# Expert weight streaming regrouped: gate tail and up projection in one transfer, down projection in one transfer except for the last expert, with the semaphores and the PE group loop adapted

A Trainium2 kernel in raw Bass, reviewed for correctness before it was run.

## The reference

~~~python
import math
import jax, jax.numpy as jnp
from jax import lax
import numpy as np
D_MODEL = 1024
BATCH = 1
SEQ = 256
DEPTH = 2
N_HEADS = 16
QK_NOPE_DIM = 64
QK_ROPE_DIM = 32
QK_DIM = QK_NOPE_DIM + QK_ROPE_DIM
V_HEAD_DIM = 64
Q_LORA_RANK = 384
KV_LORA_RANK = 256
ROPE_THETA = 10000.0
Q_BLOCK = 128
HYENA_WIDTH = 1024
HYENA_ORDER = 2
SHORT_CONV_WIDTH = 3
FILTER_EMB_DIM = 33
FILTER_HIDDEN = 64
DECAY_TARGET = 1e-2
FAST_DECAY_PCT = 0.3
SLOW_DECAY_PCT = 1.5
N_EXPERTS = 16
EC_CAPACITY_FACTOR = 2
EXPERT_FF = 1408
N_BRANCHES = 2
RMS_EPS = 1e-6
COL_Q = 0
COL_KV = COL_Q + Q_LORA_RANK
COL_KROPE = COL_KV + KV_LORA_RANK
COL_HYENA = COL_KROPE + QK_ROPE_DIM
COL_GATE = COL_HYENA + (HYENA_ORDER + 1) * HYENA_WIDTH
IN_COLS = COL_GATE + N_BRANCHES * D_MODEL
kernel_name = "hybrid_mla_hyena_ec_moe_encoder"
def rms_norm(x, w):
    xf = x.astype(jnp.float32)
    y = xf * lax.rsqrt(jnp.mean(xf * xf, axis=-1, keepdims=True) + RMS_EPS)
    return y.astype(x.dtype) * w
def rope_tables(S):
    pos = jnp.arange(S, dtype=jnp.float32)
    inv_freq = ROPE_THETA ** (-jnp.arange(0, QK_ROPE_DIM, 2, dtype=jnp.float32) / QK_ROPE_DIM)
    ang = pos[:, None] * inv_freq[None, :]
    return jnp.cos(ang), jnp.sin(ang)
def apply_rope(t, cos, sin):
    half = QK_ROPE_DIM // 2
    t1, t2 = t[..., :half], t[..., half:]
    c = cos[None, :, None, :].astype(t.dtype)
    s = sin[None, :, None, :].astype(t.dtype)
    return jnp.concatenate([t1 * c - t2 * s, t1 * s + t2 * c], axis=-1)
def block_attention(q, k, v):
    B, S, H, _ = q.shape
    nb = S // Q_BLOCK
    scale = QK_DIM ** -0.5
    qb = q.reshape(B, nb, Q_BLOCK, H, QK_DIM).transpose(1, 0, 2, 3, 4)
    def one_block(q_blk):
        s = jnp.einsum('bqhd,bkhd->bhqk', q_blk, k).astype(jnp.float32) * scale
        p = jax.nn.softmax(s, axis=-1).astype(v.dtype)
        return jnp.einsum('bhqk,bkhd->bqhd', p, v)
    o = lax.map(one_block, qb)
    return o.transpose(1, 0, 2, 3, 4).reshape(B, S, H * V_HEAD_DIM)
def mla_branch(q_lat, kv_lat, k_rope, cos, sin, q_a_norm_w, w_q_b, kv_a_norm_w, w_kv_b, q_norm_w, k_norm_w):
    B, S, _ = q_lat.shape
    q = (rms_norm(q_lat, q_a_norm_w) @ w_q_b).reshape(B, S, N_HEADS, QK_DIM)
    kv = (rms_norm(kv_lat, kv_a_norm_w) @ w_kv_b).reshape(B, S, N_HEADS, QK_NOPE_DIM + V_HEAD_DIM)
    k_nope, v = kv[..., :QK_NOPE_DIM], kv[..., QK_NOPE_DIM:]
    k_rope_h = jnp.broadcast_to(k_rope[:, :, None, :], (B, S, N_HEADS, QK_ROPE_DIM))
    k = jnp.concatenate([k_nope, k_rope_h], axis=-1)
    q = rms_norm(q, q_norm_w)
    k = rms_norm(k, k_norm_w)
    q = jnp.concatenate([q[..., :QK_NOPE_DIM], apply_rope(q[..., QK_NOPE_DIM:], cos, sin)], axis=-1)
    k = jnp.concatenate([k[..., :QK_NOPE_DIM], apply_rope(k[..., QK_NOPE_DIM:], cos, sin)], axis=-1)
    return block_attention(q, k, v)
def hyena_positional_features(L):
    pos = jnp.arange(L, dtype=jnp.float32)
    t = pos / L
    bands = (FILTER_EMB_DIM - 1) // 2
    f = jnp.linspace(1e-4, bands - 1, bands, dtype=jnp.float32)
    w = 2.0 * math.pi * t[:, None] * f[None, :]
    feats = jnp.concatenate([t[:, None], jnp.cos(w), jnp.sin(w)], axis=-1)
    tau = jnp.abs(pos - (L // 2)) / max(L // 2, 1)
    return feats, tau
def implicit_filters(feats, tau, w1, b1, fr1, w2, b2, fr2, w3):
    f32 = jnp.float32
    h = jnp.sin(fr1.astype(f32) * (feats @ w1.astype(f32) + b1.astype(f32)))
    h = jnp.sin(fr2.astype(f32) * (h @ w2.astype(f32) + b2.astype(f32)))
    h = (h @ w3.astype(f32)).reshape(feats.shape[0], HYENA_ORDER, HYENA_WIDTH)
    max_decay = math.log(DECAY_TARGET) / FAST_DECAY_PCT
    min_decay = math.log(DECAY_TARGET) / SLOW_DECAY_PCT
    deltas = jnp.linspace(min_decay, max_decay, HYENA_WIDTH, dtype=f32)
    h = h * jnp.exp(-tau[:, None, None] * jnp.abs(deltas))[:, None, :] if False else h * jnp.exp(-tau[:, None, None] * jnp.abs(deltas)[None, None, :])
    return h / jnp.sum(jnp.abs(h), axis=0, keepdims=True)
def long_conv(z, h_spec, skip):
    L = z.shape[1]
    Z = jnp.fft.rfft(z.astype(jnp.float32), n=2 * L, axis=1)
    y = jnp.fft.irfft(Z * h_spec[None], n=2 * L, axis=1)[:, L // 2: L // 2 + L]
    return y.astype(z.dtype) + z * skip
def short_conv(u, w, b):
    S = u.shape[1]
    pad = SHORT_CONV_WIDTH // 2
    up = jnp.pad(u, ((0, 0), (pad, pad), (0, 0)))
    out = b
    for j in range(SHORT_CONV_WIDTH):
        out = out + up[:, j:j + S] * w[j]
    return out
def hyena_branch(u_cols, feats, tau, conv_w, conv_b, fw1, fb1, ff1, fw2, fb2, ff2, fw3, skip):
    S = u_cols.shape[1]
    u = short_conv(u_cols, conv_w, conv_b)
    parts = jnp.split(u, HYENA_ORDER + 1, axis=-1)
    h = implicit_filters(feats, tau, fw1, fb1, ff1, fw2, fb2, ff2, fw3)
    h_spec = jnp.fft.rfft(h, n=2 * S, axis=0)
    z = parts[0]
    for n in range(HYENA_ORDER):
        z = parts[n + 1] * long_conv(z, h_spec[:, n], skip[n])
    return z
def expert_choice_ffn(h, router_w, wg, wu, wd):
    B, S, D = h.shape
    C = max(1, EC_CAPACITY_FACTOR * S // N_EXPERTS)
    aff = jax.nn.softmax((h @ router_w).astype(jnp.float32), axis=-1)
    gate, idx = lax.top_k(jnp.swapaxes(aff, 1, 2), C)
    flat_idx = idx.reshape(B, N_EXPERTS * C)
    xs = jnp.take_along_axis(h, flat_idx[..., None], axis=1).reshape(B, N_EXPERTS, C, D)
    a = jnp.einsum('becd,edf->becf', xs, wg)
    u = jnp.einsum('becd,edf->becf', xs, wu)
    o = jnp.einsum('becf,efd->becd', jax.nn.silu(a) * u, wd) * gate[..., None].astype(h.dtype)
    o = o.reshape(B, N_EXPERTS * C, D)
    return jax.vmap(lambda oi, ii: jnp.zeros((S, D), h.dtype).at[ii].add(oi))(o, flat_idx)
def setup_inputs(seed: int = 0) -> dict:
    key = jax.random.key(seed)
    ks = jax.random.split(key, 32)
    def nrm(k, shape, scale):
        return jax.random.normal(k, shape, jnp.float32) * scale
    L = DEPTH
    return {
        "x": nrm(ks[0], (BATCH, SEQ, D_MODEL), 1.0),
        "norm1_w": 1.0 + nrm(ks[1], (L, D_MODEL), 0.02),
        "w_in": nrm(ks[2], (L, D_MODEL, IN_COLS), D_MODEL ** -0.5),
        "q_a_norm_w": 1.0 + nrm(ks[3], (L, Q_LORA_RANK), 0.02),
        "w_q_b": nrm(ks[4], (L, Q_LORA_RANK, N_HEADS * QK_DIM), Q_LORA_RANK ** -0.5),
        "kv_a_norm_w": 1.0 + nrm(ks[5], (L, KV_LORA_RANK), 0.02),
        "w_kv_b": nrm(ks[6], (L, KV_LORA_RANK, N_HEADS * (QK_NOPE_DIM + V_HEAD_DIM)), KV_LORA_RANK ** -0.5),
        "q_norm_w": 1.0 + nrm(ks[7], (L, QK_DIM), 0.02),
        "k_norm_w": 1.0 + nrm(ks[8], (L, QK_DIM), 0.02),
        "short_conv_w": nrm(ks[9], (L, SHORT_CONV_WIDTH, (HYENA_ORDER + 1) * HYENA_WIDTH), SHORT_CONV_WIDTH ** -0.5),
        "short_conv_b": nrm(ks[10], (L, (HYENA_ORDER + 1) * HYENA_WIDTH), 0.02),
        "filt_w1": nrm(ks[11], (L, FILTER_EMB_DIM, FILTER_HIDDEN), FILTER_EMB_DIM ** -0.5),
        "filt_b1": nrm(ks[12], (L, FILTER_HIDDEN), 0.1),
        "filt_freq1": 1.0 + nrm(ks[13], (L, FILTER_HIDDEN), 0.02),
        "filt_w2": nrm(ks[14], (L, FILTER_HIDDEN, FILTER_HIDDEN), FILTER_HIDDEN ** -0.5),
        "filt_b2": nrm(ks[15], (L, FILTER_HIDDEN), 0.1),
        "filt_freq2": 1.0 + nrm(ks[16], (L, FILTER_HIDDEN), 0.02),
        "filt_w3": nrm(ks[17], (L, FILTER_HIDDEN, HYENA_ORDER * HYENA_WIDTH), FILTER_HIDDEN ** -0.5),
        "filt_skip": nrm(ks[18], (L, HYENA_ORDER, HYENA_WIDTH), 0.5),
        "w_attn_branch": nrm(ks[19], (L, N_HEADS * V_HEAD_DIM, D_MODEL), (N_HEADS * V_HEAD_DIM) ** -0.5),
        "w_hyena_branch": nrm(ks[20], (L, HYENA_WIDTH, D_MODEL), HYENA_WIDTH ** -0.5),
        "w_out": nrm(ks[21], (L, D_MODEL, D_MODEL), D_MODEL ** -0.5),
        "norm2_w": 1.0 + nrm(ks[22], (L, D_MODEL), 0.02),
        "router_w": nrm(ks[23], (L, D_MODEL, N_EXPERTS), D_MODEL ** -0.5),
        "expert_w_gate": nrm(ks[24], (L, N_EXPERTS, D_MODEL, EXPERT_FF), D_MODEL ** -0.5),
        "expert_w_up": nrm(ks[25], (L, N_EXPERTS, D_MODEL, EXPERT_FF), D_MODEL ** -0.5),
        "expert_w_down": nrm(ks[26], (L, N_EXPERTS, EXPERT_FF, D_MODEL), EXPERT_FF ** -0.5),
    }
def reference(x, norm1_w, w_in, q_a_norm_w, w_q_b, kv_a_norm_w, w_kv_b, q_norm_w, k_norm_w,
              short_conv_w, short_conv_b, filt_w1, filt_b1, filt_freq1, filt_w2, filt_b2, filt_freq2,
              filt_w3, filt_skip, w_attn_branch, w_hyena_branch, w_out, norm2_w, router_w,
              expert_w_gate, expert_w_up, expert_w_down):
    B, S, D = x.shape
    cos, sin = rope_tables(S)
    feats, tau = hyena_positional_features(S)
    for l in range(DEPTH):
        xn = rms_norm(x, norm1_w[l])
        cols = xn @ w_in[l]
        attn = mla_branch(cols[..., COL_Q:COL_KV], cols[..., COL_KV:COL_KROPE],
                          cols[..., COL_KROPE:COL_HYENA], cos, sin,
                          q_a_norm_w[l], w_q_b[l], kv_a_norm_w[l], w_kv_b[l], q_norm_w[l], k_norm_w[l])
        hy = hyena_branch(cols[..., COL_HYENA:COL_GATE], feats, tau, short_conv_w[l], short_conv_b[l],
                          filt_w1[l], filt_b1[l], filt_freq1[l], filt_w2[l], filt_b2[l], filt_freq2[l],
                          filt_w3[l], filt_skip[l])
        gates = jax.nn.sigmoid(cols[..., COL_GATE:].astype(jnp.float32)).astype(x.dtype)
        gates = gates.reshape(B, S, N_BRANCHES, D)
        merged = gates[:, :, 0] * (attn @ w_attn_branch[l]) + gates[:, :, 1] * (hy @ w_hyena_branch[l])
        x = x + merged @ w_out[l]
        x = x + expert_choice_ffn(rms_norm(x, norm2_w[l]), router_w[l],
                                  expert_w_gate[l], expert_w_up[l], expert_w_down[l])
    return x
_drawn_inputs = setup_inputs
def setup_inputs(seed=0):
    import zlib
    import numpy as np
    out = dict(_drawn_inputs(seed))
    spreads = {}
    factors = {'norm1_w': 3.684,
     'q_a_norm_w': 8.0,
     'kv_a_norm_w': 8.0,
     'q_norm_w': 8.0,
     'k_norm_w': 7.042,
     'short_conv_b': 4.441,
     'filt_b1': 3.136,
     'filt_freq1': 8.0,
     'filt_freq2': 8.0,
     'norm2_w': 8.0}
    for name, (base, spread) in spreads.items():
        noise = np.random.default_rng([zlib.crc32(name.encode()), seed]).standard_normal(out[name].shape)
        drawn = base * np.exp(spread * noise) if base else spread * noise
        out[name] = __import__('jax').numpy.asarray(drawn.astype(out[name].dtype))
    for name, factor in factors.items():
        out[name] = (out[name] * factor).astype(out[name].dtype)
    return out
~~~

## The kernel before

This version passed the check below.

Parts that the change does not touch are left out, as marked.

~~~python
from contextlib import ExitStack
import concourse.bass as bass
from concourse import mybir
F32 = mybir.dt.float32
ALU = mybir.AluOpType
ACT = mybir.ActivationFunctionType
AX = mybir.AxisListType
ds = bass.ds
P = 128
D, S, DEPTH = 1024, 256, 2
SB, DB = S // P, D // P
NH, NOPE, ROPE, VD = 16, 64, 32, 64
QK = NOPE + ROPE
HALF = ROPE // 2
QR, KVR = 384, 256
LAT = QR + ROPE + KVR
QB, KVB = QR // P, KVR // P
E, FF = 16, 1408
CAP = 2 * S // E
GROUP = P // CAP
NG = E // GROUP
CT = P // CAP
FB = 3
FT = FB * P
NF_TILES = FF // P
TILES = [[FB * j + b for j in range(CT) if FB * j + b < NF_TILES] for b in range(FB)]
QW = [min(FT, FF - FT * j) for j in range(CT)]
ROWS_LAST = CAP * len(TILES[FB - 1])
NF = 384
HW = 512
EPS = 1e-6
FREE = 1
X_FREE = 3
UNIT = DB * 512
NU, RING = 17, 5
UNIT0 = 2048
SLOT = DB * FF
M2AT = DB * LAT
IA = 6
A_COLS = IA * FF
SPARE = NF_TILES * D + A_COLS - 12 * 1024 - DB * S - 3072
# ... lines 42 to 45 left out
UNITS_IN_SLOT = [sum(unit_slot(n) == s for n in range(NU)) for s in range(RING)]
C_ID, C_F, C_IF = 0, 128, 128 + SB * NF
C_COS = C_IF + 3 * S
C_SIN = C_COS + SB * HALF
C_IOTA = C_SIN + SB * HALF
C_ONES = C_IOTA + P
C_FEAT = C_ONES + 1
C_EPS = C_FEAT + S
C_SUM = C_EPS + 1
C_N = C_SUM + E
KSC = QR + KVR
TWO_PI = 6.283185307179586
TWO_PI_PARTS = (6.28125, 0.0019350051879882812, 3.0199159795074593e-07)
ROUND = 12582912.0
PI_BELOW = 3.1415925
V_N1, V_QA, V_KVA = 0, DB, DB + QB
V_CW = V_KVA + KVB
V_CB = V_CW + 3 * 24
V_SKIP = V_CB + 24
V_FB1 = V_SKIP + 16
V_N = V_FB1 + 4
W_N2, W_RT = 0, DB
EP = 32
W_N = DB + DB * EP
def build(nc, x_in, vecs, fvecs, qkw_in, consts_in, decay_in, w_lat, w_q_b, units_in,
          filt12, filt3, w_gate, w_up, w_down, out):
    with ExitStack() as ctx:
        def sb(name, cols):
            return ctx.enter_context(nc.sbuf_tensor(name, [P, cols], F32))
        def sem(name):
            return ctx.enter_context(nc.semaphore(name))
        ring = sb("ring", 2 * SLOT)
        region = sb("region", 12 * 1024 + SPARE + DB * S + 3072)
        R = region[:, 0:12 * 1024]
        aT_t = region[:, 12 * 1024 + SPARE:12 * 1024 + SPARE + DB * S]
        W = region[:, 12 * 1024 + SPARE + DB * S:12 * 1024 + SPARE + DB * S + 3072]
        xt = sb("x", SB * D)
        xnT_t = sb("xnT", DB * S)
        uT_t = sb("uT", 24 * S)
        cst = sb("consts", C_N)
        vec = sb("vec", V_N)
        fvec = sb("fvec", W_N)
        qkw = sb("qkw", 2 * QK)
        small = sb("small", 340)
        ps_t = ctx.enter_context(nc.psum_tensor("ps", [P, 8, 512], F32))
# ... lines 91 to 159 left out
        hsum, hinv, hskip = small[:, 288:304], small[:, 304:320], small[:, 320:336]
        krB = uT_t[:, 2600:2664].rearrange("p (b t c) -> p b t c", b=SB, t=2)
        qsq_rows = uT_t[:, 3072:6144].rearrange("p (r c) -> p r c", c=QK)
        ksq_rows = aT_t[:, :].rearrange("p (r c) -> p r c", c=NOPE)
        pos_flat = uT_t[:, 5440:5440 + SB * E]
        sg_early = ring[:, 0:UNIT0].rearrange("p (i c) -> p i c", i=4)
        m1 = ring[:, 0:M2AT].rearrange("p (i c) -> p i c", i=DB)
        m2 = ring[:, M2AT:M2AT + QB * NH * QK].rearrange("p (i c) -> p i c", i=QB)
        def unit(n):
            a = UNIT0 + unit_slot(n) * UNIT
            return ring[:, a:a + UNIT]
        def unit8(n):
            return unit(n).rearrange("p (i c) -> p i c", i=DB)
        wkv = unit(0).rearrange("p (i c) -> p i c", i=KVB)
        wg_a = (ring[:, 0:A_COLS], region[:, NF_TILES * D:NF_TILES * D + A_COLS])
        wg_b = ring[:, A_COLS:SLOT]
        wg = [[a[:, i * FF:(i + 1) * FF] for i in range(IA)] + [wg_b[:, i * FF:(i + 1) * FF] for i in range(DB - IA)]
              for a in wg_a]
        wu = [ring[:, SLOT + i * FF:SLOT + (i + 1) * FF] for i in range(DB)]
        wd = R[:, 0:NF_TILES * D].rearrange("p (r d) -> p r d", r=NF_TILES)
        names = """one_dve x_in consts_in vec_in fvec_in qkw_in filt_in decay_in wqb_in wgb_in wu_in out_done
        norm1_rms xn_ready xnT_psum xnT_dve xnT_act lat_psum lat_rms lat_ready latT_psum latT_dve latT_act
        filt_psum arg_dve sin_act q_psum q_act kv_psum kv_dve ksq_act qkss_dve qkrms_act qw_pool kw_pool rqk_dve qkr_pool qkw_scaled qk_ready
        proj_psum conv_act conv_dve
        qkT_psum qkT_act score_psum max_dve exp_act p_dve pT_psum pT_dve pv_psum oT_act
        f3_psum h_dve habs_act habs_pool dft_psum hsum_psum spec_dve swap_act
        zT_psum z_act zf_psum prod_dve shift_act yf_dve y_psum post_dve
        gate_psum branch_psum sig_act merged_dve
        wout_psum xmid_dve norm2_rms xn2_act xn2T_psum xn2T_dve xn2T_act lgT_psum lgT_dve lg_psum lmax_dve lexp_act
        aff_dve affT_psum pos_dve pos_psum
        pick_dve xs_psum xs_dve gsel_dve gselT_psum gselT_act gate_a gate_done up_done sil_act hid_dve hT_psum hT_dve
        o_psum o_act o_dve y2_psum x_dve""".split()
        s = {n: sem(n) for n in names}
        wlat_in = [sem(f"wlat_in{k}") for k in range(2)]
        wd_in = [sem(f"wd_in{b}") for b in range(3)]
        wga_in = [sem(f"wga_in{i}") for i in range(2)]
        unit_in = [sem(f"unit_in{i}") for i in range(RING)]
        block = ctx.enter_context(nc.Block())
        @block.sync
        def _(sp):
            sp.dma_start(x3, x_in.rearrange("a (b p) d -> p (a b) d", p=P)).then_inc(s["x_in"], 16)
            sp.dma_start(cst[:, :], consts_in).then_inc(s["consts_in"], 16)
            for L in range(DEPTH):
                def unit_is_used(n):
                    if n == 0:
                        sp.wait_ge(s["kv_psum"], (L + 1) * 8)
                    elif n < 7:
                        sp.wait_ge(s["proj_psum"], L * 24 + 4 * n)
                    elif n < 15 and (n - 7) % 4 < 2:
                        sp.wait_ge(s["gate_psum"], L * 8 + (4 if n < 11 else 8))
                    elif n < 15:
                        sp.wait_ge(s["branch_psum"], L * 8 + (4 if n < 11 else 8))
                    else:
                        sp.wait_ge(s["wout_psum"], L * 4 + 2 * (n - 14))
                sp.wait_ge(s["post_dve"], L * 4 + FREE)
                sp.dma_start(vec[:, :], vecs[L]).then_inc(s["vec_in"], 16)
                sp.dma_start(qkw[:, :], qkw_in[ds(L, 1), :].to_broadcast([P, 2 * QK])).then_inc(s["qkw_in"], 16)
                sp.wait_ge(s["gate_done"], L * E + FREE)
                for k in range(2):
                    cols = slice(M2AT // 2 * k, M2AT // 2 * (k + 1))
                    sp.dma_start(ring[:, cols], w_lat[L, :, cols]).then_inc(wlat_in[k], 16)
                sp.wait_ge(s["up_done"], L * E + FREE)
                sp.dma_start(unit(1), units_in[L, 1]).then_inc(unit_in[unit_slot(1)], 16)
                sp.dma_start(m2, w_q_b[L].rearrange("(i p) c -> p i c", p=P)).then_inc(s["wqb_in"], 16)
                sp.dma_start(unit(0), units_in[L, 0]).then_inc(unit_in[unit_slot(0)], 16)
                sp.wait_ge(s["xs_dve"], L * NG + FREE)
                sp.dma_start(fvec[:, :], fvecs[L]).then_inc(s["fvec_in"], 16)
                def load_gate_a(e):
                    sp.dma_start(wg_a[e % 2], w_gate[L * E + e, :, 0:A_COLS]).then_inc(wga_in[e % 2], 16)
                def load_gate_b(e):
                    sp.dma_start(wg_b, w_gate[L * E + e, :, A_COLS:SLOT]).then_inc(s["wgb_in"], 16)
                def load_up(e):
                    sp.dma_start(ring[:, SLOT:2 * SLOT], w_up[L * E + e]).then_inc(s["wu_in"], 16)
                def load_down(e):
                    for b in range(FB):
                        cols = slice(CT * D * b, CT * D * b + len(TILES[b]) * D)
                        sp.dma_start(R[:, cols], w_down[L * E + e, :, cols]).then_inc(wd_in[b], 16)
                for n in range(2, NU):
                    if n == 3:
                        sp.wait_ge(s["q_psum"], (L + 1) * 6)
                    if n == NU - 1:
                        sp.wait_ge(s["post_dve"], (L + 1) * 4 + FREE)
                        load_down(0)
                    if n >= RING:
                        unit_is_used(n - RING)
                    sp.dma_start(unit(n), units_in[L, n]).then_inc(unit_in[unit_slot(n)], 16)
                unit_is_used(15)
                load_gate_a(0)
                load_gate_b(0)
                unit_is_used(16)
                load_up(0)
                sp.wait_ge(s["lgT_psum"], L + 1)
                sp.wait_ge(s["norm2_rms"], L + 1)
                load_gate_a(1)
                for e in range(1, E):
                    sp.wait_ge(s["gate_done"], L * E + e + FREE)
                    load_gate_b(e)
                    sp.wait_ge(s["up_done"], L * E + e + FREE)
                    load_up(e)
                    sp.wait_ge(s["o_psum"], L * E + e + FREE)
                    load_down(e)
                    if e < E - 1:
                        sp.wait_ge(s["gate_a"], L * E + e)
                        load_gate_a(e + 1)
            sp.wait_ge(s["x_dve"], DEPTH * E * 4 + X_FREE)
            sp.dma_start(out.rearrange("a (b p) d -> p (a b) d", p=P), x3).then_inc(s["out_done"], 16)
            sp.wait_ge(s["out_done"], 16)
        @block.gpsimd
        def _(pool):
            for L in range(DEPTH):
                pool.wait_ge(s["qkw_scaled"], L + 1)
                for b in range(SB):
                    pool.wait_ge(s["q_act"], L * 6 + 3 * (b + 1))
                    nc.gpsimd.tensor_tensor(
                        q4[:, b], q4[:, b], qkw[:, 0:QK].unsqueeze(1).to_broadcast([P, NH, QK]),
                        ALU.mult).then_inc(s["qw_pool"], 1)
                for b in range(SB):
                    pool.wait_ge(s["ksq_act"], L * 2 + b + 1)
                    nc.gpsimd.tensor_tensor(
                        k4[:, b, :, 0:NOPE], k4[:, b, :, 0:NOPE],
                        qkw[:, QK:QK + NOPE].unsqueeze(1).to_broadcast([P, NH, NOPE]),
                        ALU.mult).then_inc(s["kw_pool"], 1)
                pool.drain()
# ... lines 283 to 295 left out
        def _(pe):
            mm = nc.tensor.matmul
            tp = nc.tensor.transpose
            for n in ("gate_done", "up_done", "o_psum"):
                pe.sem_inc(s[n], FREE)
            for L in range(DEPTH):
                pe.wait_ge(s["consts_in"], 16)
                pe.wait_ge(s["xn_ready"], L + 1)
                for b in range(4):
# ... lines 305 to 310 left out
                for t in range(SB):
                    for i in range(DB):
                        if t == 0 and i % 4 == 0:
                            pe.wait_ge(wlat_in[i // 4], 16 * (L + 1))
                        mm(bank(3 + 2 * t, QR + ROPE), xnT[:, i, t * P:(t + 1) * P], m1[:, i, 0:QR + ROPE],
# ... lines 316 to 342 left out
                for i in range(5):
                    c0 = i * P if i < QB else QR + ROPE + (i - QB) * P
                    for t in range(SB):
                        m = tp(bank(2 + i // 2, P, (i % 2) * S + t * P), lat[:, t, c0:c0 + P], ident)
                    if i % 2 or i == 4:
                        m.then_inc(s["latT_psum"], 1)
                pe.wait_ge(s["consts_in"], 16)
                pe.wait_ge(s["filt_in"], 48 * (L + 1))
                mm(bank(7, S), w12[0:33, 0:P], cst[0:33, C_FEAT:C_FEAT + S],
                   start=True, stop=True).then_inc(s["filt_psum"], 1)
                pe.wait_ge(s["wqb_in"], 16 * (L + 1))
                pe.wait_ge(s["latT_dve"], 2 * (L + 1))
                pe.wait_ge(s["latT_act"], L + 1)
                for g in range(6):
# ... lines 357 to 363 left out
                    if g == 1:
                        pe.wait_ge(s["consts_in"], 16)
                        pe.wait_ge(s["sin_act"], 2 * L + 1)
                        mm(bank(7, S), w12[:, 64:64 + P], h1T, start=True, stop=True).then_inc(s["filt_psum"], 1)
                pe.wait_ge(unit_in[unit_slot(0)], 16 * (L * UNITS_IN_SLOT[unit_slot(0)] + 1))
                for g in range(8):
# ... lines 370 to 464 left out
                for it in range(4):
# ... lines 466 to 482 left out
                    for j in range(4):
                        m = mm(bank(4, 1, j), habs[:, j * P:(j + 1) * P], ones, start=True, stop=True)
                    m.then_inc(s["hsum_psum"], 1)
                def to_spectrum(it):
# ... lines 487 to 494 left out
                    for f in range(3):
                        if it == 0 and f == 2:
                            pe.wait_ge(s["spec_dve"], (L + 1) * 16)
                        for t in range(SB):
# ... lines 499 to 518 left out
                for i in range(DB):
                    c, j = i // 4, i % 4
                    for g in range(0 if i >= 4 else 2, 4):
                        n = 7 + 4 * c + g
                        if j == 0:
                            pe.wait_ge(unit_in[unit_slot(n)],
                                       16 * (L * UNITS_IN_SLOT[unit_slot(n)] + n // RING + 1))
                        if g == 0 and i >= 6:
                            pe.wait_ge(s["sig_act"], L * 8 + i - 1)
                        if g == 2 and i >= 2:
                            pe.wait_ge(s["merged_dve"], L * 8 + i - 1)
                        if g == 3 and i == 0:
                            pe.wait_ge(s["post_dve"], (L + 1) * 4 + FREE)
                        dst = bank(2 * (i % 2) + g // 2, S, (g % 2) * S)
# ... lines 533 to 535 left out
                        for k in range(DB):
                            m = mm(dst, unit8(n)[:, k, j * P:(j + 1) * P], (aT if g == 2 else uT)[:, k],
                                   start=k == 0, stop=k == DB - 1)
                    m.then_inc(s["branch_psum"], 1)
# ... lines 540 to 548 left out
                for c in range(2):
                    n = 15 + c
                    pe.wait_ge(unit_in[unit_slot(n)], 16 * (L * UNITS_IN_SLOT[unit_slot(n)] + n // RING + 1))
                    for t in range(SB):
                        if c and t:
                            x_transposed(0)
                        for k in range(DB):
                            if c == 0 and t == 0 and k == DB - 1:
                                pe.wait_ge(s["merged_dve"], (L + 1) * 8)
                            m = mm(bank(4 + 2 * c + t), mT[:, k, t * P:(t + 1) * P], unit8(n)[:, k],
                                   start=k == 0, stop=k == DB - 1)
                        m.then_inc(s["wout_psum"], 1)
                x_transposed(1)
                pe.wait_ge(s["fvec_in"], 16 * (L + 1))
                for i in range(DB):
                    if i % 4 == 0:
                        pe.wait_ge(s["xn2T_dve"], 2 * L + 1 + i // 4)
                        pe.wait_ge(s["xn2T_act"], 2 * L + 1 + i // 4)
                    m = mm(bank(4, S, rows=EP, row0=EP * (i % 4)), fvec[:, W_RT + i * EP:W_RT + (i + 1) * EP], aT[:, i],
                           start=i < 4, stop=i >= 4)
                m.then_inc(s["lgT_psum"], 1)
                pe.wait_ge(s["consts_in"], 16)
                pe.wait_ge(s["lgT_dve"], L + 1)
                for t in range(SB):
                    m = mm(bank(5, E, t * E), lgT[:, t * P:(t + 1) * P], cst[:, C_SUM:C_SUM + E], start=True, stop=True)
                m.then_inc(s["lg_psum"], 1)
                pe.wait_ge(s["aff_dve"], L + 1)
                for t in range(SB):
                    m = tp(bank(6, P, t * P, rows=E), aff[:, t], ident)
                m.then_inc(s["affT_psum"], 1)
                pe.wait_ge(s["consts_in"], 16)
                pe.wait_ge(s["pos_dve"], L + 1)
                for t in range(SB):
                    m = tp(bank(7, E, t * E), ptok[:, t * P:(t + 1) * P], ident[0:E, 0:E])
                m.then_inc(s["pos_psum"], 1)
                with pe.Fori(0, NG) as g:
                    pe.wait_ge(s["pick_dve"], L * NG + g + 1)
                    pe.wait_ge(s["xn2_act"], L + 1)
                    pe.wait_ge(s["o_act"], L * E + g * GROUP + FREE)
                    pe.wait_ge(s["o_dve"], L * E + g * GROUP + FREE)
                    for i in range(DB):
                        for t in range(SB):
                            m = mm(bank(i // 4, P, (i % 4) * P), xn2[:, t, i * P:(i + 1) * P], pick[:, t],
                                   start=t == 0, stop=t == SB - 1)
                        if i % 4 == 3:
                            m.then_inc(s["xs_psum"], 1)
                    pe.wait_ge(s["xs_dve"], L * NG + g + 1 + FREE)
                    for q in range(GROUP):
                        n = L * E + g * GROUP + q
                        def product(b, w, i):
                            for j in range(CT):
                                m = mm(bank(b, QW[j], rows=CAP, row0=CAP * j), xs[:, i, q * CAP:(q + 1) * CAP],
                                       w[i][:, j * FT:j * FT + QW[j]], start=i == 0, stop=i == DB - 1)
                            return m
                        pe.wait_ge(wga_in[q % 2], 8 * L * E + 32 * g + 16 * (q // 2) + 16)
                        pe.wait_ge(s["sil_act"], n + FREE)
                        for i in range(IA):
                            m = product(2, wg[q % 2], i)
                        m.then_inc(s["gate_a"], 1)
                        pe.wait_ge(s["wgb_in"], 16 * (n + 1))
                        for i in range(IA, DB):
                            m = product(2, wg[q % 2], i)
                        m.then_inc(s["gate_done"], 1)
                        pe.wait_ge(s["wu_in"], 16 * (n + 1))
                        pe.wait_ge(s["hid_dve"], n + FREE)
                        for i in range(DB):
                            m = product(3, wu, i)
                        m.then_inc(s["up_done"], 1)
                        pe.wait_ge(s["gsel_dve"], n + 1)
                        for t in range(SB):
                            m = tp(bank(4, P, t * P), gsel[:, t], ident)
                        m.then_inc(s["gselT_psum"], 1)
                        pe.wait_ge(s["hid_dve"], n + 1 + FREE)
                        for b in range(FB):
                            r = CAP * len(TILES[b])
                            m = tp(bank(5, r, b * P), hid_e[0:r, b * P:(b + 1) * P], ident[0:r, 0:r])
                        m.then_inc(s["hT_psum"], 1)
                        pe.wait_ge(s["hT_dve"], n + 1)
                        pe.wait_ge(s["o_act"], n + FREE)
                        pe.wait_ge(s["o_dve"], n + FREE)
                        for b in range(FB):
                            pe.wait_ge(wd_in[b], 16 * n + 16)
                            for c in range(2):
                                for j in range(len(TILES[b])):
                                    m = mm(bank(c, rows=CAP, row0=CAP * j),
                                           hT[:, b * P + CAP * j:b * P + CAP * (j + 1)],
                                           wd[:, CT * b + j, c * 512:(c + 1) * 512], start=b == 0,
                                           stop=j >= len(TILES[b + 1]) if b < FB - 1 else True)
                        m.then_inc(s["o_psum"], 1)
                        pe.wait_ge(s["gselT_act"], n + 1)
                        for k in range(4):
                            t, c = k // 2, k % 2
                            if k == 0:
                                pe.wait_ge(s["o_act"], n + 1 + FREE)
                            if k == 1:
                                pe.wait_ge(s["o_dve"], n + 1 + FREE)
                            pe.wait_ge(s["x_dve"], n * 4 + max(k - 1, 0) + X_FREE)
                            mm(bank(6 + k % 2), gselT[:, t * P:(t + 1) * P], o_sb[:, c * 512:(c + 1) * 512],
                               start=True, stop=True).then_inc(s["y2_psum"], 1)
        @block.scalar
        def _(act):
            af = nc.scalar.activation
            def conv(L, b):
                ch = uT_block(b)
                act.wait_ge(s["proj_psum"], L * 24 + b + 1)
                af(uT[:, ch], bank(b % 2, S), ACT.Identity, bias=vec[:, V_CB + ch:V_CB + ch + 1],
                   scale=vec[:, V_CW + 24 + ch:V_CW + 25 + ch]).then_inc(s["conv_act"], 1)
            def load_sqrt_table():
                af(small[:, 339:340], small[:, 338:339], ACT.Sqrt)
            eps = cst[:, C_EPS:C_EPS + 1]
            act.wait_ge(s["one_dve"], 1)
            for n in ("sil_act", "o_act"):
                act.sem_inc(s[n], FREE)
            for L in range(DEPTH):
                load_sqrt_table()
                act.wait_ge(s["x_dve"], L * E * 4 + X_FREE - 2)
                act.dma_start(w12, filt12[L]).then_inc(s["filt_in"], 16)
                for t in range(SB):
                    act.dma_start(w3[64 * t:64 * (t + 1)], filt3[L]).then_inc(s["filt_in"], 16)
                act.wait_ge(s["x_in"], 16)
                for t in range(SB):
                    if t == 1:
                        act.wait_ge(s["x_dve"], L * E * 4 + X_FREE)
                    af(W[:, t * D:(t + 1) * D], x3[:, t], ACT.Square, accum_out=n1[:, t:t + 1])
                act.wait_ge(s["consts_in"], 16)
                act.drain()
                af(n1[:, 2:4], n1[:, 0:2], ACT.Sqrt, bias=eps, scale=1.0 / D).then_inc(s["norm1_rms"], 1)
                act.wait_ge(s["vec_in"], 16 * (L + 1))
                for b in (1, 3):
                    act.wait_ge(s["xnT_psum"], L * 4 + b + 1)
# ... lines 679 to 715 left out
                for h in range(NH + 1):
                    if h < NH:
# ... lines 718 to 725 left out
                        conv(L, next(blocks))
                    if h >= 1 and h % 2 == 0:
                        g = h - 1
                        act.wait_ge(s["pv_psum"], L * (NH // 2) + g // 2 + 1)
                        af(aT[:, g // 2], bank(7, S), ACT.Copy).then_inc(s["oT_act"], 1)
                def sigmoids(i, dst, b):
                    act.wait_ge(s["gate_psum"], L * 8 + i + 1)
                    af(dst, bank(b), ACT.Sigmoid).then_inc(s["sig_act"], 1)
                act.dma_start(decay, decay_in).then_inc(s["decay_in"], 16)
                sigmoids(0, sg_early[:, 0], 2)
                def abs_h(it):
# ... lines 737 to 741 left out
                for it in range(4):
# ... lines 743 to 745 left out
                    act.wait_ge(s["spec_dve"], L * 16 + 4 * it + 1)
                    cs = slice(c * HW, (c + 1) * HW)
                    af(spec[0:64, n, 3, cs], spec[64:128, n, 2, cs], ACT.Copy)
                    af(spec[64:128, n, 3, cs], spec[0:64, n, 2, cs], ACT.Copy).then_inc(s["swap_act"], 1)
# ... lines 750 to 780 left out
                squares(0)
                act.wait_ge(s["fvec_in"], 16 * (L + 1))
                af(n2[:, 2:4], n2[:, 0:2], ACT.Identity, bias=eps, scale=1.0 / D)
                scaled_copies(1)
# ... lines 785 to 797 left out
                with act.Fori(0, E) as e:
                    n = L * E + e
                    act.wait_ge(s["gate_done"], n + 1 + FREE)
                    act.wait_ge(s["hid_dve"], n + FREE)
                    af(sil[:, 0:2 * P], bank(2, 2 * P), ACT.Silu)
# ... lines 803 to 805 left out
                    af(gselT, bank(4, S), ACT.Copy).then_inc(s["gselT_act"], 1)
                    act.wait_ge(s["o_psum"], n + 1 + FREE)
                    af(o_sb[:, 0:512], bank(0), ACT.Copy).then_inc(s["o_act"], 1)
        @block.vector
        def _(dve):
# ... lines 811 to 837 left out
            def rope(T, A, B, cos, sin, swap=None):
# ... lines 839 to 843 left out
                tt(T[:, :, 1], A[:, :, 1], B[:, :, 1], ALU.add)
            nc.vector.memset(small[:, 338:339], 1.0).then_inc(s["one_dve"], 1)
            for n in ("post_dve", "xs_dve", "hid_dve", "o_dve"):
                dve.sem_inc(s[n], FREE)
            dve.sem_inc(s["x_dve"], X_FREE)
            for L in range(DEPTH):
# ... lines 850 to 854 left out
                m.then_inc(s["xn_ready"], 1)
                dve.wait_ge(s["vec_in"], 16 * (L + 1))
                for b in (0, 2):
                    dve.wait_ge(s["xnT_psum"], L * 4 + b + 1)
                    for i in (2 * b, 2 * b + 1):
                        m = ts(xnT[:, i], bank(b, S, (i % 2) * S), vec[:, V_N1 + i:V_N1 + i + 1], None, ALU.mult)
                    m.then_inc(s["xnT_dve"], 1)
                dve.wait_ge(s["qkw_in"], 16 * (L + 1))
                ts(qkw[:, 0:QK], qkw[:, 0:QK], QK ** -0.5, None, ALU.mult).then_inc(s["qkw_scaled"], 1)
                dve.wait_ge(s["lat_rms"], L + 1)
# ... lines 865 to 879 left out
                sine_argument(L, 0)
                dve.wait_ge(s["consts_in"], 16)
                kraw = lat[:, :, QR:QR + ROPE]
                kr2 = small[:, 140:204].rearrange("p (b c) -> p b c", b=SB)
# ... lines 884 to 893 left out
                for g in range(8):
# ... lines 895 to 902 left out
                    if 1 <= g < 5:
                        dve.wait_ge(s["q_act"], L * 6 + (3 if g < 3 else 6))
                        r = 8 * (g - 1)
                        reduce(ssqk[:, r:r + 8], qsq_rows[:, r:r + 8], AX.X, ALU.add)
# ... lines 907 to 940 left out
                for h in range(NH + 1):
# ... lines 942 to 952 left out
                    if h < NH:
                        dve.wait_ge(s["score_psum"], L * NH + h + 1)
                        reduce(nmax[:, 2 * (h % 2):2 * (h % 2) + 2],
                               bank(3 + h % 2).rearrange("p (t k) -> p t k", t=SB), AX.X, ALU.max,
                               negate=True).then_inc(s["max_dve"], 1)
                    if h >= 1:
                        dve.wait_ge(s["pT_psum"], L * NH + g + 1)
# ... lines 960 to 962 left out
                def decayed(it):
                    if it == 0:
                        dve.wait_ge(s["decay_in"], 16 * (L + 1))
                    else:
                        dve.wait_ge(s["dft_psum"], L * 12 + 3 * it)
# ... lines 968 to 1043 left out
                for k in range(4):
# ... lines 1045 to 1047 left out
                    tt(xc, xc, bank(4 + k), ALU.add).then_inc(s["xmid_dve"], 1)
                dve.wait_ge(s["fvec_in"], 16 * (L + 1))
                for b in (0, 2):
                    dve.wait_ge(s["xn2T_psum"], L * 4 + b + 1)
# ... lines 1052 to 1085 left out
                with dve.Fori(0, NG) as g:
                    for t in range(SB):
                        m = tt(pick[:, t].rearrange("p (q c) -> p q c", q=GROUP),
                               cst[:, C_IOTA:C_IOTA + P].rearrange("p (q c) -> p q c", q=GROUP),
                               pos[:, t, ds(g * GROUP, GROUP)].unsqueeze(2).to_broadcast([P, GROUP, CAP]),
                               ALU.is_equal)
                    m.then_inc(s["pick_dve"], 1)
                    for b in range(2):
                        dve.wait_ge(s["xs_psum"], 2 * (L * NG + g) + b + 1)
                        m = tt(xs[:, 4 * b:4 * b + 4], bank(b).rearrange("p (i c) -> p i c", i=4),
                               fvec[:, W_N2 + 4 * b:W_N2 + 4 * b + 4].unsqueeze(2).to_broadcast([P, 4, P]),
                               ALU.mult)
                    m.then_inc(s["xs_dve"], 1)
                    for q in range(GROUP):
                        e = g * GROUP + q
                        n = L * E + e
                        for t in range(SB):
# ... lines 1103 to 1105 left out
                        dve.wait_ge(s["sil_act"], n + 1 + FREE)
                        dve.wait_ge(s["up_done"], n + 1 + FREE)
                        tt(hid_e[:, 0:2 * P], sil[:, 0:2 * P], bank(3, 2 * P), ALU.mult)
                        tt(hid_e[0:ROWS_LAST, 2 * P:FT], sil[0:ROWS_LAST, 2 * P:FT],
                           bank(3, P, 2 * P, rows=ROWS_LAST), ALU.mult).then_inc(s["hid_dve"], 1)
                        dve.wait_ge(s["hT_psum"], n + 1)
                        copy(hT[:, 0:2 * P + ROWS_LAST], bank(5, 2 * P + ROWS_LAST)).then_inc(s["hT_dve"], 1)
                        dve.wait_ge(s["o_psum"], n + 1 + FREE)
                        copy(o_sb[:, 512:1024], bank(1)).then_inc(s["o_dve"], 1)
                        for k in range(4):
# ... lines 1116 to 1119 left out
def constants():
    import numpy as np
    k = np.arange(NF // 2)[:, None]
    th = np.pi * (2 * k + 1) / NF
    f = th * np.arange(S)[None, :]
    g = th * (np.arange(S)[None, :] + S // 2)
    cf, sf, ci, si = np.cos(f), -np.sin(f), 2 / NF * np.cos(g), -2 / NF * np.sin(g)
    fwd = np.concatenate([cf[:P], sf[:P], cf[P:], sf[P:]])
    inv = np.concatenate([ci[:P], si[:P], ci[P:], si[P:]])
    c = np.zeros((P, C_N), np.float32)
    c[:, C_ID:C_ID + P] = np.eye(P)
# ... lines 1131 to 1142 left out
    w = f32(2.0 * np.pi) * tm[:, None] * np.linspace(1e-4, bands - 1, bands, dtype=f32)[None]
    feats = np.concatenate([tm[:, None], np.cos(w), np.sin(w)], -1)
    c[0:33, C_FEAT:C_FEAT + S] = feats.T
    c[:, C_EPS] = EPS
# ... lines 1147 to 1153 left out
def kernel(**inputs):
    import concourse.bacc as bacc
    import numpy as np
    from concourse.bass_utils import run_bass_kernel_spmd
    a = {k: np.asarray(v) for k, v in inputs.items()}
    def cols(v):
        return v.reshape(DEPTH, -1, P).transpose(0, 2, 1)
    def k_major(w):
        return w.reshape(DEPTH, -1, P, w.shape[-1]).transpose(0, 2, 1, 3)
    def k_major_experts(w, tiles):
        w = w.reshape(DEPTH * E, -1, P, w.shape[-1])[:, tiles]
        return w.transpose(0, 2, 1, 3).reshape(DEPTH * E, P, -1)
    small = np.zeros((DEPTH, P, 4), np.float32)
    for i, name in enumerate(("filt_b1", "filt_freq1", "filt_b2", "filt_freq2")):
        small[:, 0:64, i] = a[name]
    vecs = np.concatenate([cols(a["norm1_w"]), cols(a["q_a_norm_w"]), cols(a["kv_a_norm_w"]),
                           cols(a["short_conv_w"].reshape(DEPTH, -1)), cols(a["short_conv_b"]),
                           cols(a["filt_skip"].reshape(DEPTH, -1)), small], 2)
    router = np.pad(k_major(a["router_w"]), ((0, 0), (0, 0), (0, 0), (0, EP - E)))
    fvecs = np.concatenate([cols(a["norm2_w"]), router.reshape(DEPTH, P, -1)], 2)
    qkw = np.concatenate([a["q_norm_w"], a["k_norm_w"]], 1)
    w_in = k_major(a["w_in"])
    kv0, rope0, hy0 = QR, QR + KVR, QR + KVR + ROPE
    gate0 = hy0 + 3 * D
    w_lat = np.concatenate([w_in[..., 0:QR], w_in[..., rope0:hy0], w_in[..., kv0:rope0]], 3).reshape(DEPTH, P, -1)
    w_kv = k_major(a["w_kv_b"]).reshape(DEPTH, P, KVB, NH, 2, NOPE).transpose(0, 1, 2, 4, 3, 5)
    units = [w_kv.reshape(DEPTH, P, UNIT)]
    def half(w, c0):
        return w[..., c0:c0 + HW].reshape(DEPTH, P, UNIT)
    w_a, w_h, w_o = k_major(a["w_attn_branch"]), k_major(a["w_hyena_branch"]), k_major(a["w_out"])
    for c in range(2):
        units += [half(w_in, hy0 + p * D + c * HW) for p in range(3)]
    for c in range(2):
        units += [half(w_in, gate0 + c * HW), half(w_in, gate0 + D + c * HW), half(w_a, c * HW), half(w_h, c * HW)]
    units += [half(w_o, 0), half(w_o, HW)]
    filt12 = np.zeros((DEPTH, 64, 192), np.float32)
    filt12[:, 0:33, 0:64] = a["filt_w1"]
    filt12[:, :, 64:128] = a["filt_w2"]
    consts, decay = constants()
    feed = {
        "x_in": a["x"], "vecs": vecs, "fvecs": fvecs, "qkw": qkw, "consts": consts, "decay": decay,
        "w_lat": w_lat, "w_q_b": a["w_q_b"], "units": np.stack(units, 1), "filt12": filt12,
        "filt3": a["filt_w3"],
        "w_gate": k_major_experts(a["expert_w_gate"], range(DB)), "w_up": k_major_experts(a["expert_w_up"], range(DB)),
        "w_down": k_major_experts(a["expert_w_down"], [r for tiles in TILES for r in tiles]),
    }
    nc = bacc.Bacc("TRN2", target_bir_lowering=False, num_devices=1, dynamic_dma_scratch_size=2048)
    arrays, args = {}, []
    for name, v in feed.items():
        v = np.ascontiguousarray(v)
        arrays[name + "_dram"] = v
        args.append(nc.dram_tensor(name + "_dram", v.shape, mybir.dt.from_np(v.dtype), kind="ExternalInput").ap())
    args.append(nc.dram_tensor("out_dram", (1, S, D), F32, kind="ExternalOutput").ap())
    build(nc, *args)
    r = run_bass_kernel_spmd(nc, [arrays], core_ids=[0])
    return r.results[0]["out_dram"]
~~~

## The change

The change cuts the number of weight DMAs per expert and makes the merged ones larger. The last two k-tiles of the gate weight and the whole up weight become one host-side array `w_gbu`, loaded by one transfer. The down weight also becomes one transfer, except for the last expert of a layer, which keeps three pieces so that the tail can start early. Expert 0 still gets its gate tail and up weight separately, because ring unit 16 is released later than unit 15, and the next gate-A load is issued earlier in the SP loop.

~~~diff
--- before.py
+++ after.py
@@ -67,9 +67,9 @@
 W_N2, W_RT = 0, DB
 EP = 32
 W_N = DB + DB * EP
 def build(nc, x_in, vecs, fvecs, qkw_in, consts_in, decay_in, w_lat, w_q_b, units_in,
-          filt12, filt3, w_gate, w_up, w_down, out):
+          filt12, filt3, w_ga, w_gbu, w_down, out):
     with ExitStack() as ctx:
         def sb(name, cols):
             return ctx.enter_context(nc.sbuf_tensor(name, [P, cols], F32))
         def sem(name):
@@ -174,11 +174,12 @@
         wg_a = (ring[:, 0:A_COLS], region[:, NF_TILES * D:NF_TILES * D + A_COLS])
         wg_b = ring[:, A_COLS:SLOT]
         wg = [[a[:, i * FF:(i + 1) * FF] for i in range(IA)] + [wg_b[:, i * FF:(i + 1) * FF] for i in range(DB - IA)]
               for a in wg_a]
+        wgbu = ring[:, A_COLS:2 * SLOT]
         wu = [ring[:, SLOT + i * FF:SLOT + (i + 1) * FF] for i in range(DB)]
         wd = R[:, 0:NF_TILES * D].rearrange("p (r d) -> p r d", r=NF_TILES)
-        names = """one_dve x_in consts_in vec_in fvec_in qkw_in filt_in decay_in wqb_in wgb_in wu_in out_done
+        names = """one_dve x_in consts_in vec_in fvec_in qkw_in filt_in decay_in wqb_in wgbu_in out_done
         norm1_rms xn_ready xnT_psum xnT_dve xnT_act lat_psum lat_rms lat_ready latT_psum latT_dve latT_act
         filt_psum arg_dve sin_act q_psum q_act kv_psum kv_dve ksq_act qkss_dve qkrms_act qw_pool kw_pool rqk_dve qkr_pool qkw_scaled qk_ready
         proj_psum conv_act conv_dve
         qkT_psum qkT_act score_psum max_dve exp_act p_dve pT_psum pT_dve pv_psum oT_act
@@ -224,14 +225,17 @@
                 sp.dma_start(unit(0), units_in[L, 0]).then_inc(unit_in[unit_slot(0)], 16)
                 sp.wait_ge(s["xs_dve"], L * NG + FREE)
                 sp.dma_start(fvec[:, :], fvecs[L]).then_inc(s["fvec_in"], 16)
                 def load_gate_a(e):
-                    sp.dma_start(wg_a[e % 2], w_gate[L * E + e, :, 0:A_COLS]).then_inc(wga_in[e % 2], 16)
-                def load_gate_b(e):
-                    sp.dma_start(wg_b, w_gate[L * E + e, :, A_COLS:SLOT]).then_inc(s["wgb_in"], 16)
-                def load_up(e):
-                    sp.dma_start(ring[:, SLOT:2 * SLOT], w_up[L * E + e]).then_inc(s["wu_in"], 16)
+                    sp.dma_start(wg_a[e % 2], w_ga[L * E + e]).then_inc(wga_in[e % 2], 16)
+                def load_gate_b_up(e):
+                    sp.dma_start(wgbu, w_gbu[L * E + e]).then_inc(s["wgbu_in"], 16)
+                def load_gate_b_up_first(k):
+                    cols = (slice(0, SLOT - A_COLS), slice(SLOT - A_COLS, 2 * SLOT - A_COLS))[k]
+                    sp.dma_start(wgbu[:, cols], w_gbu[L * E, :, cols]).then_inc(s["wgbu_in"], 16)
                 def load_down(e):
+                    sp.dma_start(R[:, 0:NF_TILES * D], w_down[L * E + e]).then_inc(wd_in[0], 16)
+                def load_down_last(e):
                     for b in range(FB):
                         cols = slice(CT * D * b, CT * D * b + len(TILES[b]) * D)
                         sp.dma_start(R[:, cols], w_down[L * E + e, :, cols]).then_inc(wd_in[b], 16)
                 for n in range(2, NU):
@@ -244,24 +248,22 @@
                         unit_is_used(n - RING)
                     sp.dma_start(unit(n), units_in[L, n]).then_inc(unit_in[unit_slot(n)], 16)
                 unit_is_used(15)
                 load_gate_a(0)
-                load_gate_b(0)
+                load_gate_b_up_first(0)
                 unit_is_used(16)
-                load_up(0)
+                load_gate_b_up_first(1)
                 sp.wait_ge(s["lgT_psum"], L + 1)
                 sp.wait_ge(s["norm2_rms"], L + 1)
                 load_gate_a(1)
                 for e in range(1, E):
-                    sp.wait_ge(s["gate_done"], L * E + e + FREE)
-                    load_gate_b(e)
-                    sp.wait_ge(s["up_done"], L * E + e + FREE)
-                    load_up(e)
-                    sp.wait_ge(s["o_psum"], L * E + e + FREE)
-                    load_down(e)
                     if e < E - 1:
                         sp.wait_ge(s["gate_a"], L * E + e)
                         load_gate_a(e + 1)
+                    sp.wait_ge(s["up_done"], L * E + e + FREE)
+                    load_gate_b_up(e)
+                    sp.wait_ge(s["o_psum"], L * E + e + FREE)
+                    (load_down if e < E - 1 else load_down_last)(e)
             sp.wait_ge(s["x_dve"], DEPTH * E * 4 + X_FREE)
             sp.dma_start(out.rearrange("a (b p) d -> p (a b) d", p=P), x3).then_inc(s["out_done"], 16)
             sp.wait_ge(s["out_done"], 16)
         @block.gpsimd
@@ -580,9 +582,9 @@
                 pe.wait_ge(s["pos_dve"], L + 1)
                 for t in range(SB):
                     m = tp(bank(7, E, t * E), ptok[:, t * P:(t + 1) * P], ident[0:E, 0:E])
                 m.then_inc(s["pos_psum"], 1)
-                with pe.Fori(0, NG) as g:
+                def group(g, last):
                     pe.wait_ge(s["pick_dve"], L * NG + g + 1)
                     pe.wait_ge(s["xn2_act"], L + 1)
                     pe.wait_ge(s["o_act"], L * E + g * GROUP + FREE)
                     pe.wait_ge(s["o_dve"], L * E + g * GROUP + FREE)
@@ -593,9 +595,10 @@
                         if i % 4 == 3:
                             m.then_inc(s["xs_psum"], 1)
                     pe.wait_ge(s["xs_dve"], L * NG + g + 1 + FREE)
                     for q in range(GROUP):
-                        n = L * E + g * GROUP + q
+                        e = g * GROUP + q
+                        n = L * E + e
                         def product(b, w, i):
                             for j in range(CT):
                                 m = mm(bank(b, QW[j], rows=CAP, row0=CAP * j), xs[:, i, q * CAP:(q + 1) * CAP],
                                        w[i][:, j * FT:j * FT + QW[j]], start=i == 0, stop=i == DB - 1)
@@ -604,13 +607,13 @@
                         pe.wait_ge(s["sil_act"], n + FREE)
                         for i in range(IA):
                             m = product(2, wg[q % 2], i)
                         m.then_inc(s["gate_a"], 1)
-                        pe.wait_ge(s["wgb_in"], 16 * (n + 1))
+                        pe.wait_ge(s["wgbu_in"], 16 * (L * (E + 1) + 1 + e))
                         for i in range(IA, DB):
                             m = product(2, wg[q % 2], i)
                         m.then_inc(s["gate_done"], 1)
-                        pe.wait_ge(s["wu_in"], 16 * (n + 1))
+                        pe.wait_ge(s["wgbu_in"], 16 * (L * (E + 1) + 2 + e))
                         pe.wait_ge(s["hid_dve"], n + FREE)
                         for i in range(DB):
                             m = product(3, wu, i)
                         m.then_inc(s["up_done"], 1)
@@ -626,9 +629,12 @@
                         pe.wait_ge(s["hT_dve"], n + 1)
                         pe.wait_ge(s["o_act"], n + FREE)
                         pe.wait_ge(s["o_dve"], n + FREE)
                         for b in range(FB):
-                            pe.wait_ge(wd_in[b], 16 * n + 16)
+                            if b == 0:
+                                pe.wait_ge(wd_in[0], 16 * n + 16)
+                            elif last and q == GROUP - 1:
+                                pe.wait_ge(wd_in[b], 16 * (L + 1))
                             for c in range(2):
                                 for j in range(len(TILES[b])):
                                     m = mm(bank(c, rows=CAP, row0=CAP * j),
                                            hT[:, b * P + CAP * j:b * P + CAP * (j + 1)],
@@ -644,8 +650,11 @@
                                 pe.wait_ge(s["o_dve"], n + 1 + FREE)
                             pe.wait_ge(s["x_dve"], n * 4 + max(k - 1, 0) + X_FREE)
                             mm(bank(6 + k % 2), gselT[:, t * P:(t + 1) * P], o_sb[:, c * 512:(c + 1) * 512],
                                start=True, stop=True).then_inc(s["y2_psum"], 1)
+                with pe.Fori(0, NG - 1) as g:
+                    group(g, False)
+                group(NG - 1, True)
         @block.scalar
         def _(act):
             af = nc.scalar.activation
             def conv(L, b):
@@ -1189,13 +1198,14 @@
     filt12 = np.zeros((DEPTH, 64, 192), np.float32)
     filt12[:, 0:33, 0:64] = a["filt_w1"]
     filt12[:, :, 64:128] = a["filt_w2"]
     consts, decay = constants()
+    w_gate, w_up = (k_major_experts(a[w], range(DB)) for w in ("expert_w_gate", "expert_w_up"))
     feed = {
         "x_in": a["x"], "vecs": vecs, "fvecs": fvecs, "qkw": qkw, "consts": consts, "decay": decay,
         "w_lat": w_lat, "w_q_b": a["w_q_b"], "units": np.stack(units, 1), "filt12": filt12,
         "filt3": a["filt_w3"],
-        "w_gate": k_major_experts(a["expert_w_gate"], range(DB)), "w_up": k_major_experts(a["expert_w_up"], range(DB)),
+        "w_ga": w_gate[:, :, 0:A_COLS], "w_gbu": np.concatenate([w_gate[:, :, A_COLS:], w_up], 2),
         "w_down": k_major_experts(a["expert_w_down"], [r for tiles in TILES for r in tiles]),
     }
     nc = bacc.Bacc("TRN2", target_bir_lowering=False, num_devices=1, dynamic_dma_scratch_size=2048)
     arrays, args = {}, []
~~~

## The check

The check is the build for the chip, then a run in the instruction-level simulator with its race detector on. The run must end, and the outputs must be finite and agree with the reference within bounds. The ways it can end:

A. it passes
B. a data race: two accesses to the same memory (SBUF, PSUM or DRAM) that nothing orders, a PSUM bank conflict among them
C. a semaphore race: a wait that different increments can meet, or an increment or clear that is not ordered with a wait and can change what the wait sees
D. deadlock or hang: instructions wait on each other for ever, whether the build finds the cycle, the simulator stops, or the run times out
E. NaN or inf turns up in an output or on the way
F. wrong values: finite, but they differ from the reference by more than the check allows
G. a read of memory that was never written or still holds another tile's data, or an access out of bounds
H. the build refuses the kernel: no space, an operand or instruction that the hardware rules do not allow, or a check of the builder such as low-precision accumulation
I. the chip stops the program with an error

## The review, before the run

**`wgbu_in`, expert 0 (least trusted).** `load_gate_b_up_first(0)` and `load_gate_b_up_first(1)` both end in `.then_inc(s["wgbu_in"], 16)`. Between their issues SP runs only `unit_is_used(16)`, a wait on `wout_psum`. Nothing makes the second transfer wait for the first to land, so both can be in flight.

PE then waits for `16 * (L * (E + 1) + 1 + e)`, which is 16 at L=0, e=0, out of a possible 32. Increments of either DMA can meet that wait. The Trainium skill's "DMA: Bandwidth & Descriptors" says that DMAs from one issuing engine do not complete in FIFO order. It also says that two in-flight DMAs sharing a semaphore make an intermediate wait unsound.

The old code used `wgb_in` and `wu_in` here. The rest of the kernel avoids this pattern. `wlat_in` has two semaphores and `unit_in` has one per slot. `filt_in` is awaited only at its full 48, and the split down load uses one `wd_in` per piece.

**`wgbu_in`, experts 1 to 15.** Expert 0 contributes 32 and each later expert 16, so in layer 0 the count after expert e≥1 has landed is 16*(2+e). The gate-tail wait asks for 16*(1+e). For e=1 that is 32, already reached by expert 0's two loads.

The DMA `load_gate_b_up(1)` is issued after expert 0's `up_done`. It writes `ring[:, A_COLS:2 * SLOT]` while PE may read `wg_b` in `product(2, wg[q % 2], i)` for i=6,7. Only the later wait, 16*(2+e), covers the transfer, and it stands after those matmuls. This is a real data race on every expert but the first. On a chip it could also give wrong gate values. It arises later than the expert 0 wait.

**Reuse of `wgbu`.** `load_gate_b_up(e)` waits for `up_done >= L*E+e+FREE`. That means expert e-1's up product is done, and its gate product precedes it in PE order. Write-after-read is safe.

**Gate A.** `load_gate_a(e + 1)` overwrites expert e-1's half and waits for `gate_a >= L*E+e`, which is exactly expert e-1's increment. PE's wait on `wga_in` counts eight loads per parity per layer, 128 = 8*E. Safe.

**Down weights.** `wd_in[0]` gets one 16 per expert in both forms, matching `16 * n + 16`. `wd_in[1]` and `wd_in[2]` get one per layer, matching `16 * (L + 1)` under `last and q == GROUP - 1`. Each load from expert 1 on follows `o_psum` of the previous expert, and expert 0's follows `post_dve`. Safe.

**Deadlock.** At trip e, SP waits only on expert e-1's `gate_a`, `up_done` and `o_psum`. These need loads already issued. No cycle.

**Layer change.** The `w_lat` load still follows `gate_done`, and `m2`, which reaches into the gate-tail region, still follows `up_done`. The FREE offsets are untouched.

**Shapes.** A_COLS is 8448 and SLOT is 11264, so `wgbu` has 14080 columns. The host concatenates 2816 + 11264 = 14080. The two slices of `load_gate_b_up_first` meet at 2816 and end at 14080. The `feed` order matches the new `build` arguments, and `np.ascontiguousarray` handles the slice `w_ga`. Rows are 56320 bytes for `wgbu` and 45056 for down.

**Loop split.** `Fori(0, NG - 1)` followed by `group(NG - 1, True)` covers all four groups. `e` is affine in the register `g`, as in the vector loop. The PSUM banks and start/stop flags are as before.

**Numerics and uninitialised reads.** Arithmetic is unchanged, and no newly unwritten bytes are read.

Two faults stand: an ambiguous wait at expert 0 and an early read from expert 1 on. The first is reached earlier. If the race detector treats same-queue DMA increments as ordered, the data race would be reported instead.

Chances: A 2%, B 40%, C 51%, D 1%, E 1%, F 3%, G 1%, H 1%, I 0%.

Forecast: C

## The result

The version failed with a semaphore race.

~~~text
SemaphoreRace: PE (I-1638) waits for semaphore $109 wgbu_in >= 16, which can be met by SP (I-98) (incremented it to 16) and also by SP (I-100) (incremented it to 32): on hardware the wait may pass after either.
~~~

## The repair

A later version passed the same check. Against the failing version:

~~~diff
--- before.py
+++ after.py
@@ -602,23 +602,22 @@
                             for j in range(CT):
                                 m = mm(bank(b, QW[j], rows=CAP, row0=CAP * j), xs[:, i, q * CAP:(q + 1) * CAP],
                                        w[i][:, j * FT:j * FT + QW[j]], start=i == 0, stop=i == DB - 1)
                             return m
                         pe.wait_ge(wga_in[q % 2], 8 * L * E + 32 * g + 16 * (q // 2) + 16)
                         pe.wait_ge(s["sil_act"], n + FREE)
                         for i in range(IA):
                             m = product(2, wg[q % 2], i)
                         m.then_inc(s["gate_a"], 1)
-                        pe.wait_ge(s["wgbu_in"], 16 * (L * (E + 1) + 1 + e))
+                        pe.wait_ge(s["wgbu_in"], 16 * (L * (E + 1) + 2 + e))
                         for i in range(IA, DB):
                             m = product(2, wg[q % 2], i)
                         m.then_inc(s["gate_done"], 1)
-                        pe.wait_ge(s["wgbu_in"], 16 * (L * (E + 1) + 2 + e))
                         pe.wait_ge(s["hid_dve"], n + FREE)
                         for i in range(DB):
                             m = product(3, wu, i)
                         m.then_inc(s["up_done"], 1)
                         pe.wait_ge(s["gsel_dve"], n + 1)
                         for t in range(SB):
                             m = tp(bank(4, P, t * P), gsel[:, t], ident)
                         m.then_inc(s["gselT_psum"], 1)
                         pe.wait_ge(s["hid_dve"], n + 1 + FREE)
~~~

## Which parts matter

Each of these was run through the same check:

- only the part of the repair at lines 611 to 611 (from `pe.wait_ge(s["wgbu_in"], 16 * (L * (E + 1) + 1 + e))`) of the failing version: passed the check
- only the part of the repair at lines 615 to 615 (from `pe.wait_ge(s["wgbu_in"], 16 * (L * (E + 1) + 2 + e))`) of the failing version: failed with a semaphore race, as before

## Why

**The lines.** Expert 0's gate tail and up weight arrive in two transfers, `load_gate_b_up_first(0)` and `load_gate_b_up_first(1)`. Both end in `.then_inc(s["wgbu_in"], 16)`. Between the two issues SP executes only `unit_is_used(16)`, a wait on `wout_psum`. That wait says ring unit 16 is free. It says nothing about the first transfer having landed, so both can be in flight.

PE then executes `pe.wait_ge(s["wgbu_in"], 16 * (L * (E + 1) + 1 + e))` before `product(2, wg[q % 2], i)` for i = 6 and 7. At L = 0, e = 0 this asks for 16.

**How the message comes about.** A wait for exactly 16 on `wgbu_in` occurs only at L = 0, e = 0, so the wait named by the tool is expert 0's gate-tail wait in layer 0. The increments to 16 and to 32 are the first two on that semaphore, the two first loads. Nothing orders the second increment after the wait, so either can meet it, and the wait does not identify the gate tail. The version before kept `wgb_in` and `wu_in` apart, one awaited transfer each.

**A second defect in the same line.** Expert 0 adds 32 and each later expert adds 16. After expert e ≥ 1 has landed in layer 0, the count is 16 * (2 + e). The gate-tail wait asks for 16 * (1 + e). At e = 1 that is 32, already reached by expert 0's loads.

The merged transfer for expert 1 writes `ring[:, A_COLS:2 * SLOT]` and is covered only by the later wait, which stands after the gate-tail matmuls. By the code this is an unordered read of `wg_b`. The printed message names the expert 0 wait alone, so no run above shows it reported.

**What repairs it.** The repair raises the gate-tail wait to `16 * (L * (E + 1) + 2 + e)`. At e = 0 it asks for 32, which needs both first transfers complete. At e ≥ 1 it asks for exactly the count after that expert's merged transfer.

At e ≥ 1 only that expert's transfer can be in flight on the semaphore. SP issues `load_gate_b_up(e)` after `up_done` of the previous expert, and PE reaches that only after passing the previous wait. In layer 1 the base is 16 * 17 = 272, which equals the 17 increments of layer 0. This is a cure, and it closes the early read at later experts too.

The run of parts confirms it: this line alone passed. Removing the second wait alone failed with a semaphore race as before. That removal is only cleanup, because after the first edit the second wait has the same value and is already met.

**Cost.** Expert 0's gate tail now waits for the up weight. The split still lets its first piece start before unit 16 is free. Later experts lose nothing, since their tail and up weight are one transfer.

An alternative would give expert 0's gate tail its own semaphore and correct the later counts. Not run.

**Not settled.** No run isolates the early read at e ≥ 1, so whether and how the tool would report it is open.

## On a chip

It can do harm on a chip: the Trainium skill's "DMA: Bandwidth & Descriptors" says that two transfers in flight on one semaphore can fill a partial count between them, so PE could pass 16 and multiply by stale bytes in expert 0's gate tail. By the code, the too-low count at experts 1 to 15 lets PE read `wg_b` while its load may still be in flight, which could give wrong values without an error. No chip run is shown, and how often either would happen is not known.

## The review in hindsight

The review was right. The deciding step was to list both transfers that end in `.then_inc(s["wgbu_in"], 16)`, note that SP waits only for `unit_is_used(16)` between them, and set PE's wait of 16 against a possible 32. Its sentence "Increments of either DMA can meet that wait." is what the tool reported.

Comparing with `wlat_in`, `unit_in`, `filt_in` and `wd_in` showed that in those places the kernel gives transfers that may be in flight together and are awaited separately their own semaphores, or awaits the full sum.

It also counted 16*(2+e) landed against 16*(1+e) awaited and found the early read at experts 1 to 15. It then chose between two faults by asking which is reached first, expert 0's wait or expert 1's read, and the tool's report agrees with that order. It kept 40% on a data race because it could not tell how the detector treats increments from one queue. The result shows that the detector did not take them as ordered for this wait. No real flaw stands out.

## What to carry to other kernels

When loads are merged onto one semaphore, list every transfer that can be in flight on it at each wait. A wait for less than their full sum names none of them, even when one engine issues them in order. Check that the wait asks for the sum, that each transfer has its own semaphore, or that the issuer waits for one to land before it starts the next, and that no further transfer on that semaphore can start before the wait has passed or the issuer has waited for the transfers it counts to land. If the first trip adds more increments than later trips, tabulate the landed count against the awaited count for trips 0 and 1: an offset chosen for trip 0 can be already met on every later trip.
